# A change to a kernel

A Trainium2 kernel in raw Bass. Each change is traced through the code before it is run; then its result is given, and at the end why.

## The inputs

From the reference program:

~~~python
D_MODEL = 1024
BATCH = 1
SEQ = 1024
DEPTH = 1
GLA_HEADS = 4
GLA_DK = 64
GLA_DV = 128
GLA_RANK = 16
GLA_TAU = 16.0
GLA_CHUNK = 16
DIFF_HEADS = 4
DIFF_DH = 64
DIFF_DV = 2 * DIFF_DH
Q_BLOCK = 128
ALIBI_MAX_BIAS = 8.0
D_FF = 2816
EPS = 1e-6
N_BRANCH = 2
N_MOD = 9
GLA_KW = GLA_HEADS * GLA_DK
GLA_VW = GLA_HEADS * GLA_DV
DIFF_QW = DIFF_HEADS * 2 * DIFF_DH
DIFF_VW = DIFF_HEADS * DIFF_DV
IN_SIZES = (GLA_KW, GLA_KW, GLA_VW, GLA_VW, GLA_RANK, DIFF_QW, DIFF_QW, DIFF_VW, N_BRANCH * D_MODEL)
IN_COLS = GLA_KW * 2 + GLA_VW * 2 + GLA_RANK + DIFF_QW * 2 + DIFF_VW + N_BRANCH * D_MODEL
kernel_name = "hybrid_gla_diffattn_macaron_adaln"
_drawn_inputs = setup_inputs
def setup_inputs(seed: int = 0) -> dict:
    key = jax.random.key(seed)
    ks = jax.random.split(key, 24)
    L, D = DEPTH, D_MODEL
    nrm = jax.random.normal
    def gain(k, n):
        return 1.0 + 0.02 * nrm(k, (L, n), jnp.float32)
    return {
        "x": nrm(ks[0], (BATCH, SEQ, D), jnp.float32),
        "c": nrm(ks[1], (BATCH, D), jnp.float32),
        "w_ada": nrm(ks[2], (L, D, N_MOD * D), jnp.float32) * (0.5 * D ** -0.5),
        "b_ada": 0.02 * nrm(ks[3], (L, N_MOD * D), jnp.float32),
        "ffn1_norm": gain(ks[4], D),
        "ffn1_w_in": nrm(ks[5], (L, D, 2 * D_FF), jnp.float32) * D ** -0.5,
        "ffn1_w_out": nrm(ks[6], (L, D_FF, D), jnp.float32) * D_FF ** -0.5,
        "mix_norm": gain(ks[7], D),
        "w_in": nrm(ks[8], (L, D, IN_COLS), jnp.float32) * D ** -0.5,
        "gla_alpha_w2": nrm(ks[9], (L, GLA_RANK, GLA_KW), jnp.float32) * GLA_RANK ** -0.5,
        "gla_alpha_b": 0.1 * nrm(ks[10], (L, GLA_KW), jnp.float32),
        "gla_head_norm": gain(ks[11], GLA_DV),
        "diff_lq1": 0.1 * nrm(ks[12], (L, DIFF_DH), jnp.float32),
        "diff_lk1": 0.1 * nrm(ks[13], (L, DIFF_DH), jnp.float32),
        "diff_lq2": 0.1 * nrm(ks[14], (L, DIFF_DH), jnp.float32),
        "diff_lk2": 0.1 * nrm(ks[15], (L, DIFF_DH), jnp.float32),
        "diff_head_norm": gain(ks[16], DIFF_DV),
        "w_branch_a": nrm(ks[17], (L, GLA_VW, D), jnp.float32) * GLA_VW ** -0.5,
        "w_branch_b": nrm(ks[18], (L, DIFF_VW, D), jnp.float32) * DIFF_VW ** -0.5,
        "w_out": nrm(ks[19], (L, D, D), jnp.float32) * D ** -0.5,
        "ffn2_norm": gain(ks[20], D),
        "ffn2_w_in": nrm(ks[21], (L, D, 2 * D_FF), jnp.float32) * D ** -0.5,
        "ffn2_w_out": nrm(ks[22], (L, D_FF, D), jnp.float32) * D_FF ** -0.5,
        "final_norm": 1.0 + 0.02 * nrm(ks[23], (D,), jnp.float32),
    }
def setup_inputs(seed=0):
    import zlib
    import numpy as np
    out = dict(_drawn_inputs(seed))
    spreads = {}
    factors = {'b_ada': 2.951,
     'ffn1_norm': 8.0,
     'mix_norm': 8.0,
     'gla_alpha_b': 8.0,
     'gla_head_norm': 23.342,
     'diff_lq1': 7.387,
     'diff_lk1': 3.125,
     'diff_lq2': 64.0,
     'diff_lk2': 6.233,
     'diff_head_norm': 64.0,
     'ffn2_norm': 30.442,
     'final_norm': 8.42}
    for name, (base, spread) in spreads.items():
        noise = np.random.default_rng([zlib.crc32(name.encode()), seed]).standard_normal(out[name].shape)
        drawn = base * np.exp(spread * noise) if base else spread * noise
        out[name] = __import__('jax').numpy.asarray(drawn.astype(out[name].dtype))
    for name, factor in factors.items():
        out[name] = (out[name] * factor).astype(out[name].dtype)
    return out
~~~

## The kernel

This version passes the check below. Parts that the changes do not touch are left out, as marked.

~~~python
import numpy as np
import concourse.bass as bass
from concourse import mybir
from contextlib import ExitStack
F32 = mybir.dt.float32
F32R = mybir.dt.float32r
I32 = mybir.dt.int32
ALU = mybir.AluOpType
ACT = mybir.ActivationFunctionType
AX = mybir.AxisListType
P = 128
D = 1024
S = 1024
KT = D // P
TT = S // P
HALF = S // 2
D_FF = 2816
FT = D_FF // P
GROUPS = FT // 2
DOWN = 2 * KT
EPS = 1e-6
N_MOD = 9
# ... lines 23 to 25 left out
FFN_HS = 192
# ... lines 27 to 63 left out
def build_program(nc, a, out):
    ctx = ExitStack()
    with ctx:
        def sb(name, shape, dt=F32):
            return ctx.enter_context(nc.sbuf_tensor(name, shape, dt))
        def sem(name):
            return ctx.enter_context(nc.semaphore(name))
# ... lines 71 to 74 left out
        ident = sb("ident", [P, P])
        ones = sb("ones", [P, P])
        vec = sb("vec", [P, P])
        vecT = sb("vecT", [P, P])
        mod = sb("mod", [P, N_MOD * KT])
        scale_c = sb("scale_c", [P, 3, KT])
        gate_c = sb("gate_c", [P, 2, KT])
        dsh = sb("dsh", [P, 2, 4])
        c_act = sb("c_act", [P, KT])
# ... lines 84 to 89 left out
        def stage():
            return ExitStack()
        def at(st_, name, shape, dt=F32):
            return st_.enter_context(nc.sbuf_tensor(name, shape, dt))
# ... lines 94 to 104 stand in the diff
            at(st_, "pad_t4", [P, (48 + 8) * 1024 // 4])
            t4_raw = at(st_, "t4_raw", [P, 4, HALF])
        with stage() as st_:
            bufs = at(st_, "bufs", [P, 4, HALF])
            s1_raw = at(st_, "s1_raw", [P, HALF])
            ada_half = at(st_, "ada_half", [P, 2, HALF])
            ada_acc = at(st_, "ada_acc", [P, D])
# ... lines 112 to 121 left out
        u2_b, u3_b, g0_b, g1_b = [bufs[:, j, :] for j in range(4)]
# ... lines 123 to 150 left out
        B00, B10, B11, T4 = block_of(0, 0), block_of(0, 1), block_of(1, 1), (t4[:, 0], t4[:, 1])
        T3, T2, T1 = (t32[:, 0], t32[:, 1]), (t32[:, 2], t32[:, 3]), (t1[:, 0], t1[:, 1])
# ... lines 153 to 193 left out
        ps = [ctx.enter_context(nc.psum_tensor(f"ps{i}", [P, HALF], F32)) for i in range(8)]
        def fm(name):
            return vecT[:, ROWS[name][0]:ROWS[name][1]]
        vec_in = sem("vec_in")
        const_ready = sem("const_ready")
# ... lines 199 to 205 stand in the diff
        ada_used = sem("ada_used")
        half_in = [sem(f"half_in{j}") for j in range(2)]
        half_used = sem("half_used")
        dsh_ready = sem("dsh_ready")
        gate_ready = sem("gate_ready")
        hs_high = sem("hs_high")
        hs_ready = sem("hs_ready")
        hs_used = sem("hs_used")
        combined = sem("combined")
        classic_done = sem("classic_done")
# ... lines 216 to 222 left out
        ada_sum = sem("ada_sum")
        mod_ready = sem("mod_ready")
# ... lines 225 to 241 left out
        silu_ready = sem("silu_ready")
        prod_ready = sem("prod_ready")
# ... lines 244 to 246 left out
        acc_done = sem("acc_done")
# ... lines 248 to 401 left out
        def tile(t):
            return slice(t * P, (t + 1) * P)
# ... lines 404 to 410 left out
        def k_products(eng, t, c, levels):
            for l in levels:
# ... lines 413 to 420 stand in the diff
            return group_hs(f, g) + 11
        def down_hs(f, g):
            return group_hs(f, g + 1) + (0 if isinstance(g, int) and g == GROUPS - 1 else 7)
        def step(f, t, what):
            return STEPS * (f * (FT - CLASSIC) + t - CLASSIC) + what
# ... lines 426 to 435 left out
        def outs_before(f, g):
            return f * (14 * (GROUPS - 1) + 15) + 14 * g
        def out_count(f, g, i, last):
            return outs_before(f, g) + i + 1 - (1 if not last and i > 7 else 0)
# ... lines 440 to 448 stand in the diff
            hi, lo = {"T1": T1, "T2": T2, "T3": T3, "T4": T4}[what]
            return hi[:, i, :], lo[:, i, :]
        @block.sync
        def _(sp):
            def columns(u, w, c):
                if u < SLOTS:
                    sp.wait_ge(hs_ready, (188, 191, 192)[u])
                else:
                    sp.wait_ge(w_split, u - SLOTS + 1)
                sp.dma_start(w_raw[:, u % SLOTS, :].rearrange("p (k m) -> p k m", k=KT),
                             w[:, c].rearrange("(k p) m -> p k m", p=P)).then_inc(w_in_sem[u % SLOTS], 16)
            def ffn_columns(f, slot, c, freed):
                if freed is not None:
                    sp.wait_ge(hs_ready, freed)
                sp.dma_start(w_raw[:, slot, :].rearrange("p (k m) -> p k m", k=KT),
                             W_IN[f][:, c].rearrange("(k p) m -> p k m", p=P)).then_inc(w_in_sem[slot], 16)
            def gate_col(f, slot, t, freed):
                ffn_columns(f, slot, bass.ds(t * P, P), freed)
            def up_col(f, slot, t, freed):
                ffn_columns(f, slot, bass.ds(D_FF + t * P, P), freed)
            def out_rows(f, slot, t, freed):
                sp.wait_ge(hs_ready, freed)
# ... lines 471 to 481 stand in the diff
                sp.dma_start(ada_half[:, c, :], a["w_ada"][0][k * P:(k + 1) * P, bass.ds(m * D + c * HALF, HALF)]
                             ).then_inc(half_in[c], 16)
            def ffn(f):
                H = f * FFN_HS
# ... lines 486 to 488 left out
                    gate_col(f, 2, 1, None)
                else:
# ... lines 491 to 505 stand in the diff
                    ada_piece(3, 1)
                def body(g, m=None, more=True):
                    b = group_hs(f, g)
                    out_rows(f, 1, 2 * g - 1, b + 6)
                    gate_col(f, 2, 2 * g + 1, b + 7)
                    if m is not None:
                        ada_piece(m, 2)
                        ada_piece(m, 3)
                    up_col(f, 0, 2 * g + 1, b + 10)
                    if m is not None:
                        ada_piece(m, 4)
                    if more:
                        gate_col(f, 1, 2 * g + 2, b + 11)
                    else:
                        out_rows(f, 1, 2 * g, b + 11)
                    if m is not None:
                        for q in range(5, 12):
                            ada_piece(m, q)
                    if more:
                        up_col(f, 2, 2 * g + 2, b + 17)
                        out_rows(f, 0, 2 * g, b + 18)
                    else:
                        out_rows(f, 2, 2 * g + 1, b + 17)
                    if m is not None:
                        for q in range(12, 2 * KT):
                            ada_piece(m, q)
                        if not (isinstance(m, int) and m == N_MOD - 1):
                            ada_piece(m + 1, 0)
                            ada_piece(m + 1, 1)
                first = 1
                if f == 0:
                    first = N_MOD - 2
                    with sp.Fori(1, first - 1) as g:
                        body(g, g + 2)
                    body(first - 1, N_MOD - 1)
                with sp.Fori(first, GROUPS - 1) as g:
# ... lines 542 to 561 stand in the diff
                columns(u, w, slice(c, c + P))
            starts = [C_GA, C_GQ, C_GQ + P, C_GK, C_GK + P] + [C_GV + P * hd for hd in range(GLA_H)]
# ... lines 564 to 568 left out
            for u, c in enumerate(starts):
                mix_columns(u, W, c)
                if u == SLOTS - 1:
                    sp.wait_ge(acc_done, DOWN * GROUPS)
                    sp.dma_start(w2b[0:GLA_RANK, :], a["gla_alpha_w2"][0]).then_inc(w2_in, 16)
                    sp.dma_start(w2b[GLA_RANK:GLA_RANK + 1, :], a["gla_alpha_b"]).then_inc(w2_in, 16)
                    sp.dma_start(h_dram, h[:].rearrange("p k s -> p (k s)")).then_inc(spill, 16)
            for (what, br, i), u in BRANCH_UNIT.items():
                if what == "gate":
                    mix_columns(u, W, C_GATE + D * br + P * i)
                else:
                    wb = (a["w_branch_a"][0], a["w_branch_b"][0])[br]
                    n = MB + u
                    sp.wait_ge(w_split, n - SLOTS + 1)
# ... lines 583 to 597 left out
        def _(pool):
# ... lines 599 to 632 left out
            def split_unit(u):
                slot = u % SLOTS
                pool.wait_ge(w_in_sem[slot], 16 * mix_loads(u))
                if u < SLOTS:
                    pool.wait_ge(hs_used, FFN_HS - 4 + 2 * u)
                else:
                    pool.wait_ge(unit_done, u - SLOTS + 1)
                nc.gpsimd.tensor_scalar(w_hi[:, slot, :], w_raw[:, slot, :], 1.0, 0.0,
                                        ALU.mult, ALU.add).then_inc(w_high, 1)
# ... lines 642 to 647 left out
            def classic_unit(f, c):
# ... lines 649 to 655 stand in the diff
                                        ALU.mult, ALU.add).then_inc(hs_high, 2)
                pool.wait_ge(hs_high, f * FFN_HS + 2 * c + 2)
                nc.gpsimd.tensor_tensor(w_lo[:, slot, :], w_raw[:, slot, :], w_hi[:, slot, :].bitcast(F32),
                                        ALU.subtract).then_inc(hs_ready, 2)
            def split_hs(n, ring, src):
                pool.wait_ge(hs_used, n - HS_SLOTS + 1)
                pool.sem_inc(w_go, 1)
                hi, lo = w_hi[:, ring // 2, hs_cols(ring)], w_lo[:, ring // 2, hs_cols(ring)]
                nc.gpsimd.tensor_scalar(hi, src, 1.0, 0.0, ALU.mult, ALU.add).then_inc(hs_high, 1)
                pool.wait_ge(hs_high, n + 1)
                nc.gpsimd.tensor_tensor(lo, src, hi.bitcast(F32), ALU.subtract).then_inc(hs_ready, 1)
            def adds(n, first=0, last=2 * KT):
                for hf, k in SQUARES[n][first:last]:
# ... lines 669 to 674 left out
                    nc.gpsimd.tensor_tensor(rstd[n][hf], rstd[n][hf], sq_b[n][c % 2], ALU.add).then_inc(sq_used, 1)
# ... lines 676 to 707 left out
            def t_low(q, what, i):
                hi, lo = t_place(what, i)
                pool.wait_ge(thi_ready, thi_index(q, what, i))
                nc.gpsimd.tensor_tensor(lo, t_raw_place(what, i), hi.bitcast(F32), ALU.subtract).then_inc(tlo_pool, 1)
            def token_sums(q):
                pool.wait_ge(uhi_ready, piece(2 * q, 1, KT - 1) + 1)
                pool.wait_ge(un2_ready, piece(2 * q, 1, KT - 1) // 2 + 1)
                for i in (1, 3):
# ... lines 716 to 718 left out
                    pool.wait_ge(t_pool, t_index(q, "T1", i))
# ... lines 720 to 726 stand in the diff
                up = (gate + 1) % SLOTS
                g0, g1 = [w_raw[:, gate, j * HALF:(j + 1) * HALF] for j in range(2)]
                u0, u1 = [w_raw[:, up, j * HALF:(j + 1) * HALF] for j in range(2)]
                c = 4 * (f * (FT - CLASSIC) + t - CLASSIC)
                pool.wait_ge(w_in_sem[gate], 16 * loads[0])
                pool.wait_ge(w_in_sem[up], 16 * loads[1])
                split_hs(n, ring % HS_SLOTS, u0)
                nc.gpsimd.tensor_tensor(s1_raw[:], g0, g1, ALU.add).then_inc(combined, 1)
                nc.gpsimd.tensor_tensor(g0, u0, g0, ALU.subtract).then_inc(combined, 1)
                pool.wait_ge(combined, c + 2)
                nc.gpsimd.tensor_tensor(u0, s1_raw[:], u0, ALU.subtract).then_inc(combined, 1)
                pool.wait_ge(combined, c + 3)
                split_hs(n + 1, (ring + 1) % HS_SLOTS, u0)
                if midway is not None:
                    midway()
                split_hs(n + 2, (ring + 2) % HS_SLOTS, g0)
                split_hs(n + 3, (ring + 3) % HS_SLOTS, s1_raw[:])
                split_hs(n + 4, (ring + 4) % HS_SLOTS, u1)
                split_hs(n + 5, (ring + 5) % HS_SLOTS, g1)
                nc.gpsimd.tensor_tensor(u1, u1, u0, ALU.subtract).then_inc(combined, 1)
                pool.wait_ge(combined, c + 4)
                split_hs(n + 6, (ring + 6) % HS_SLOTS, u1)
            def out_tiles(n, ring, raw, loads):
                for j in range(2):
                    pool.wait_ge(w_in_sem[raw[j]], 16 * loads[j])
# ... lines 752 to 759 stand in the diff
                def body(g, midway=None):
                    b = group_hs(f, g)
                    l0 = f * (FFN_LOADS + MIX_LOADS) + 2 * g
                    fast_tile(f, 2 * g, b, 2, 1, (l0, l0), midway)
                    out_tiles(b + 7, 3, (0, 1), (l0 + 1, l0 + 1))
                    fast_tile(f, 2 * g + 1, b + 11, 1, 2, (l0 + 1, l0 + 2))
# ... lines 766 to 772 left out
            pool.wait_ge(mod_ready, N_MOD)
# ... lines 774 to 797 left out
        def _(act):
# ... lines 799 to 843 left out
            def t_high(q, what, i):
                done = t_pool if i % 2 else t_dve
                act.wait_ge(done, t_index(q, "T4" if what == "T2" else what, i))
                if what == "T3":
                    act.wait_ge(tlo_pool if i % 2 else tlo_dve, tlo_index(q, "T1", i))
# ... lines 849 to 869 stand in the diff
                for hf in range(2):
                    high(f, 1, 1, hf)
            def fast_tile(f, t, jj, n, freed):
                if not (isinstance(t, int) and t == CLASSIC):
                    act.wait_ge(tile_step, step(f, t - 1, PROD1))
                act.wait_ge(hs_used, n + 1)
                nc.scalar.activation(u2_b, ps[0][:], ACT.Copy).then_inc(p1_kept, 1)
                for hf, what in ((1, C11), (0, C10)):
                    act.wait_ge(tile_step, step(f, t, what))
                    g = (g0_b, g1_b)[hf]
                    nc.scalar.activation(g, g, ACT.Silu).then_inc(silu_ready, 1)
                act.wait_ge(hs_used, freed)
                for hf, what in ((0, PROD0), (1, PROD1)):
# ... lines 883 to 891 stand in the diff
                    fast_tile(f, 2 * g, 0, b, b + 11)
                    fast_tile(f, 2 * g + 1, 1, b + 11, b + 11)
                body(1)
                with act.Fori(2, GROUPS) as g:
                    body(g)
            def copy(out_, in_, done, scale=1.0):
                nc.scalar.activation(out_, in_, ACT.Copy, scale=scale).then_inc(done, 1)
            def mixer():
# ... lines 900 to 909 left out
                for b in range(4):
                    act.wait_ge(ez_ready, b + 1)
                    nc.scalar.activation(la_b[b], la_b[b], ACT.Ln, bias=ones[:, 0:1]).then_inc(lz_ready, 1)
# ... lines 913 to 1136 left out
            for i in range(2 * TT):
                hf, kg, t = i // 8, i // 4 % 2, 4 * (i // 8) + i % 4
                act.wait_ge(y_t, i + 1)
# ... lines 1140 to 1164 stand in the diff
                    dve.wait_ge(half_used, i - 1)
# ... lines 1166 to 1173 stand in the diff
                dve.wait_ge(mod_ready, m + 1)
                nc.vector.scalar_tensor_tensor(scale_c[:, n, :], mod[:, m * KT:(m + 1) * KT], 1.0, fm(g),
                                               ALU.add, ALU.mult).then_inc(scale_ready, 1)
            def out_residual(m, hf):
# ... lines 1178 to 1181 left out
                nc.vector.scalar_tensor_tensor(h[:, m, half(hf)], ps[2 * ((m + 1) % 4) + hf][:],
                                               mod[:, 5 * KT + m:5 * KT + m + 1], h[:, m, half(hf)],
                                               ALU.mult, ALU.add).then_inc(res_ready, 1)
            def norm(n):
                dve.wait_ge(scale_ready, n + 1)
                for i in range(2 * KT + 1):
# ... lines 1188 to 1198 left out
                    if i >= 1:
                        hf, k = by_half[i - 1]
                        if k % 2 == 0:
# ... lines 1202 to 1204 left out
                            nc.vector.scalar_tensor_tensor(lo, un_place(n, hf, k),
                                                           mod[:, 3 * n * KT + k:3 * n * KT + k + 1],
                                                           hi.bitcast(F32), ALU.add, ALU.subtract).then_inc(ulo_dve, 1)
            def t_low(q, what, i):
                hi, lo = t_place(what, i)
                dve.wait_ge(thi_ready, thi_index(q, what, i))
                nc.vector.tensor_tensor(lo, t_raw_place(what, i), hi.bitcast(F32), ALU.subtract).then_inc(tlo_dve, 1)
            def token_sums(q):
                sh = 6 * q * KT + 4
                nc.vector.tensor_tensor(dsh[:, q, :], mod[:, sh:sh + 4], mod[:, sh - 4:sh], ALU.subtract).then_inc(dsh_ready, 1)
# ... lines 1215 to 1217 left out
                for i in (0, 2):
# ... lines 1219 to 1221 left out
                    nc.vector.scalar_tensor_tensor(u01, u11, dsh[:, q, i:i + 1], u01, ALU.add,
                                                   ALU.subtract).then_inc(t_dve, 1)
                    dve.wait_ge(t_dve, t_index(q, "T1", i))
                    nc.vector.scalar_tensor_tensor(u11, u11, shift, u00, ALU.add, ALU.subtract).then_inc(t_dve, 1)
# ... lines 1226 to 1263 stand in the diff
                dve.wait_ge(hs_used, n + 2)
                nc.vector.tensor_tensor(u2_b, u2_b, ps[1][:], ALU.add).then_inc(tile_step, 1)
                piece_of()
                dve.wait_ge(tile_step, step(f, t, U2))
                dve.wait_ge(hs_used, n + 3)
                nc.vector.tensor_tensor(u3_b, u2_b, ps[3][:], ALU.add).then_inc(tile_step, 1)
                piece_of()
# ... lines 1271 to 1276 stand in the diff
                piece_of()
                dve.wait_ge(silu_ready, s_ + 2)
                nc.vector.tensor_tensor(g0_b, g0_b, ps[0][:], ALU.mult).then_inc(tile_step, 1)
                dve.wait_ge(hs_used, n + 7)
                nc.vector.tensor_tensor(u2_b, u2_b, ps[2][:], ALU.add).then_inc(tile_step, 1)
                dve.wait_ge(tile_step, step(f, t, C01))
                nc.vector.tensor_tensor(g1_b, g1_b, u2_b, ALU.mult).then_inc(tile_step, 1)
            def residual(f, g, last, piece_of):
                for i in range(2 * KT):
                    hf, m = ffn_place(g, i, last)
                    if i == DOWN - 1 or (i == 7 and not last):
                        dve.wait_ge(hs_used, down_hs(f, g) + (2 if i == 7 else 4))
                    else:
                        dve.wait_ge(out_done, out_count(f, g, i, last))
                    nc.vector.scalar_tensor_tensor(h[:, m, half(hf)], ps[4 + i % 4][:], gate_c[:, f, m:m + 1],
                                                   h[:, m, half(hf)], ALU.mult, ALU.add).then_inc(acc_done, 1)
# ... lines 1293 to 1298 stand in the diff
                    left = iter(range(2 * KT if m is not None else 0))
                    def piece_of():
                        q = next(left, None)
# ... lines 1302 to 1315 stand in the diff
                    fast_tile(f, 2 * g + 1, b + 11, piece_of)
                    for hf in range(2):
                        low(f, 2 * g + 1, 1, hf)
                    for q in range(2 * KT):
# ... lines 1320 to 1326 stand in the diff
                    body(first, True)
                    first += 1
                else:
                    body(1)
                with dve.Fori(first, GROUPS) as g:
# ... lines 1332 to 1339 left out
            def low_scaled(out_, x, scale, hi, done):
                nc.vector.scalar_tensor_tensor(out_, x, scale, hi.bitcast(F32), ALU.mult, ALU.subtract).then_inc(done, 1)
            def mixer():
# ... lines 1343 to 1563 left out
                for br in range(2):
# ... lines 1565 to 1567 left out
                    for m in range(KT):
# ... lines 1569 to 1574 left out
                        for hf in range(2):
# ... lines 1576 to 1582 left out
                            else:
                                nc.vector.tensor_tensor(sig_b[hf], sig_b[hf], product, ALU.mult).then_inc(gz_ready, 1)
                                dve.wait_ge(gz_ready, 2 * m + hf + 1)
                                nc.vector.tensor_tensor(z[m][:, half(hf)], z[m][:, half(hf)], sig_b[hf],
                                                        ALU.add).then_inc(zz_ready, 1)
# ... lines 1588 to 1601 left out
            nc.vector.tensor_scalar(lams[:, 5:6], lams[:, 4:5], -LAM_INIT, None, ALU.add).then_inc(lam_ready, 1)
            dve.wait_ge(vec_t, 1)
            nc.vector.tensor_copy(vecT[:, 0:N_ROWS], ps[7][:, 0:N_ROWS]).then_inc(vecT_ready, 1)
            dve.wait_ge(vecT_ready, 1)
            nc.vector.tensor_copy(gains[:, 0:1], fm("gla_head_norm")).then_inc(gains_ready, 1)
            nc.vector.tensor_scalar(gains[:, 1:2], fm("diff_head_norm"), 1.0 - LAM_INIT, None,
# ... lines 1608 to 1616 stand in the diff
            norm(0)
            ffn(0)
# ... lines 1619 to 1622 left out
            for hf in range(2):
                dve.wait_ge(rstd_ready, 6 + hf + 1)
                for k in range(KT):
                    s = slice(hf * HALF, (hf + 1) * HALF)
                    g0 = ROWS["final_norm"][0] + k
                    nc.vector.scalar_tensor_tensor(h[:, k, s], h[:, k, s], vecT[:, g0:g0 + 1], rstd[3][hf],
                                                   ALU.mult, ALU.mult).then_inc(y_ready, 1)
        @block.tensor
        def _(pe):
# ... lines 1632 to 1635 left out
            def mean_square(n, hf):
                pe.wait_ge(sq_used, half_added(n, hf))
                nc.tensor.matmul(ps[2 + hf][:], ones[:], rstd[n][hf], start=True, stop=True).then_inc(ms_done, 1)
            def first_units():
                for hf in range(2):
                    for i in range(2):
                        pe.wait_ge(w_split, i + 1)
                        for k in range(KT):
# ... lines 1644 to 1647 left out
                                       (u_hi[:, hf, k, :], u_lo[:, hf, k, :]), k == 0, k == KT - 1)
                            if (hf, i, k) == (0, 0, 0):
# ... lines 1650 to 1664 stand in the diff
                for k in range(KT):
                    if first is not None:
                        pe.wait_ge(made, first + 2 * k + 2)
                    c = slice(k * P, (k + 1) * P)
                    for w, u in ((w_hi, u_hi), (w_hi, u_lo), (w_lo, u_hi)):
                        for hf in range(2):
                            mm = nc.tensor.matmul(ps[bank + hf][:], w[:, slot, c], u[:, hf, k, :],
                                                  start=(k == 0 and u is u_hi and w is w_hi),
                                                  stop=(k == KT - 1 and w is w_lo))
                return mm
            def classic(f, t):
                n = 2 * f
                for hf in ((0, 1), (1, 0))[t]:
                    for i in range(2):
                        unit = 2 * t + i
                        pe.wait_ge(hs_ready, f * FFN_HS + 2 * unit + 2)
                        for k in range(KT):
                            if t == 0 and i == 0:
                                j = piece(n, hf, k)
                                pe.wait_ge(ulo_pool if k % 2 else ulo_dve, j // 2 + 1)
                            hi, lo = block_of(hf, k // 4)
                            mm = three(ps[4 - 4 * t + 2 * i + hf][:],
                                       (w_hi[:, unit % SLOTS, tile(k)], w_lo[:, unit % SLOTS, tile(k)]),
# ... lines 1688 to 1695 stand in the diff
                pe.wait_ge(hs_ready, n + 1)
# ... lines 1697 to 1704 left out
                mm.then_inc(hs_used, 1)
# ... lines 1706 to 1710 left out
            def fast_tile(f, t, n, ring, sums=None):
                fresh = isinstance(t, int) and t == CLASSIC
                if fresh:
                    pe.wait_ge(prod_ready, 4 * f + 4)
                else:
                    pe.wait_ge(tile_step, step(f, t - 1, PROD0))
                product(n, ring, B00, 0, True)
                if fresh:
                    sums_in(f, t, "T2")
                product(n + 1, ring + 1, T2, 1, True)
                if fresh:
                    sums_in(f, t, "T3")
                product(n + 2, ring + 2, T3, 3, True)
                if fresh:
                    sums_in(f, t, "T4")
                else:
                    pe.wait_ge(tile_step, step(f, t - 1, C01))
                product(n + 3, ring + 3, T1, 2, True)
                if sums is not None:
                    sums()
                k = f * (FT - CLASSIC) + t - CLASSIC
                pe.wait_ge(p1_kept, k + 1)
                product(n + 4, ring + 4, B10, 0, False)
                pe.wait_ge(tile_step, step(f, t, U3))
                product(n + 5, ring + 5, T4, 3, True)
                pe.wait_ge(tile_step, step(f, t, C11))
                product(n + 6, ring + 6, B11, 2, False)
            def down(f, g, n, ring, norm=None):
# ... lines 1739 to 1753 left out
                if not (isinstance(g, int) and g == 0):
                    pe.wait_ge(acc_done, 2 * KT * (f * GROUPS + g))
                pe.wait_ge(hlo_ready, 2 * (f * FT + 2 * g + 2))
                for i in range(2 * KT):
# ... lines 1758 to 1761 left out
                    if i >= 4:
                        pe.wait_ge(acc_done, 2 * KT * (f * GROUPS + g) + i - 3)
                    for j in range(1 if last and i < 4 else 0, 2):
                        mm = part(i, j)
                    if i == DOWN - 1:
                        mm.then_inc(hs_used, 4 if last else 2)
                    elif i == 7 and not last:
                        mm.then_inc(hs_used, 2)
                    else:
                        mm.then_inc(out_done, 1)
            def ffn(f):
                classic(f, 0)
                classic(f, 1)
# ... lines 1775 to 1782 stand in the diff
                        pe.wait_ge(mod_ready, g + 2)
                    down(f, g - 1, n + 7, 3)
# ... lines 1785 to 1791 stand in the diff
                else:
                    body(1)
                with pe.Fori(first, GROUPS) as g:
                    body(g)
# ... lines 1796 to 2095 left out
            nc.tensor.matmul(ps[6][:, 0:2], ones[0:1, :], lams[0:1, 0:2], start=True, stop=True).then_inc(lam_ps, 1)
            pe.wait_ge(vec_in, 16 * len(ROWS))
            nc.tensor.transpose(ps[7][:, 0:N_ROWS], vec[0:N_ROWS, :], ident[0:N_ROWS, 0:N_ROWS]).then_inc(vec_t, 1)
# ... lines 2099 to 2115 stand in the diff
            mean_square(3, 1)
            for i in range(2 * TT):
# ... lines 2118 to 2142 left out
~~~

## The check

Each version is built for the chip and then run in the instruction-level simulator with its race detector on. The run must end, and the outputs must be finite and agree with the reference within bounds. A version can fail by a data race, a semaphore race, a deadlock, NaN or inf, wrong values, a read of memory that it has not written, or a refusal by the build. The simulator fills memory that was never written with NaN and refuses most reads of bytes that still belong to an earlier tile. The race detector takes semaphore waits and drains, with what follows from them, as order. Queue order serves between TensorE's matmuls and transposes, except in the row-tile case below; on another engine it does not order a compute instruction's write after an earlier compute instruction's read, whatever the distance. It also counts as data races, when nothing orders them, two engines on one PSUM bank and 32-partition quadrant, reads included; two matmuls from different row tiles of one tiling mode into one bank and quadrant; and two Pool instructions in which different Q7 cores both read or both write the same 16 partitions, the cores being counted from each operand's start partition. A wait on an engine's compute instruction covers its earlier compute instructions. Most reads of SBUF or PSUM bytes last written under another tensor's name are refused, padding included.

## Change 1, to the kernel above

~~~diff
--- before.py
+++ after.py
@@ -94,11 +94,12 @@
         FRONT = 18 * 1024
         with stage() as st_:
             at(st_, "pad_pro", [P, FRONT // 4])
-            x_tile = [at(st_, f"x_tile{j}", [P, D])[:] for j in range(3)]
-            ada_full = at(st_, "ada_full", [P, KT, D])
-            ada_acc01 = [at(st_, f"ada_acc{j}", [P, D])[:] for j in range(2)]
+            x_tile = [at(st_, f"x_tile{j}", [P, D])[:] for j in range(TT)]
             lamv = at(st_, "lamv", [1, 4, DIFF_DH])
             lamj = at(st_, "lamj", [1, DIFF_DH])
+        with stage() as st_:
+            at(st_, "pad_ada", [P, (FRONT + 96 * 1024) // 4])
+            ada_full = at(st_, "ada_full", [P, KT, D])
         with stage() as st_:
             at(st_, "pad_un", [P, (FRONT + 32 * 1024) // 4])
             unf = at(st_, "unf", [P, 4, 4, HALF])
@@ -199,7 +200,7 @@
         vec_t = sem("vec_t")
         vecT_ready = sem("vecT_ready")
         c_ready = sem("c_ready")
-        x_in = [sem(f"x_in{j}") for j in range(3)]
+        x_in = [sem(f"x_in{j}") for j in range(TT)]
         x_t = sem("x_t")
         h_act = sem("h_act")
         ada_in = [sem(f"ada_in{j}") for j in range(KT)]
@@ -413,8 +414,10 @@
                 e = first_halves(ed[c][:, l * P:(l + 1) * P], l)
                 mult = eng.tensor_tensor(e, e, first_halves(gk[c][:, tile(t)], l), ALU.mult)
             return mult
-        def sum_bank(m):
-            return ps[6] if isinstance(m, int) and m == 1 else ps[7]
+        def sum_cols(m):
+            if isinstance(m, int) and m < 3:
+                return (ps[7][:, 0:KT], ps[6][:, KT:2 * KT], ps[0][:, 0:KT])[m]
+            return ps[7][:, 0:KT]
         def group_hs(f, g):
             return f * FFN_HS + 8 + 18 * (g - 1)
         def second_hs(f, g):
@@ -440,9 +443,9 @@
         def t_index(q, what, i):
             return 8 * q + 4 * (i // 2) + ("T1", "T3", "T2", "T4").index(what) + 1
         def tlo_index(q, what, i):
-            return 8 * q + 2 * ("T1", "T2", "T3", "T4").index(what) + i // 2 + 1
+            return 8 * q + 2 * ("T2", "T1", "T3", "T4").index(what) + i // 2 + 1
         def thi_index(q, what, i):
-            return 16 * q + 4 * ("T1", "T2", "T3", "T4").index(what) + i + 1
+            return 16 * q + 4 * ("T2", "T1", "T3", "T4").index(what) + i + 1
         def t_raw_place(what, i):
             return {"T1": unf[:, 0, i], "T3": unf[:, 1, i], "T2": unf[:, 3, i], "T4": t4_raw[:, i]}[what]
         def t_place(what, i):
@@ -471,11 +474,11 @@
                 sp.dma_start(w_raw[:, slot, :], W_OUT[f][bass.ds(t * P, P), :]).then_inc(w_in_sem[slot], 16)
             def ada_whole(m, k):
                 if m > 0:
-                    sp.wait_ge(ada_used, k + 1)
+                    sp.wait_ge(ada_used, KT * (m - 1) + k + 1)
                 sp.dma_start(ada_full[:, k, :], a["w_ada"][0][k * P:(k + 1) * P, m * D:(m + 1) * D]
                              ).then_inc(ada_in[k], 16)
             def ada_piece(m, q):
-                i = 2 * KT * (m - 2) + q
+                i = 2 * KT * (m - 3) + q
                 if not (isinstance(i, int) and i < 2):
                     sp.wait_ge(half_used, i - 1)
                 k, c = q // 2, q % 2
@@ -491,15 +494,12 @@
                     for r, load in enumerate((gate_col, up_col, gate_col)):
                         sp.wait_ge(w_split, MIX_UNITS - SLOTS + r + 1)
                         load(f, r, r // 2, None)
+                if f == 0:
+                    for k in range(KT):
+                        ada_whole(2, k)
                 up_col(f, 0, 1, H + 2)
-                if f == 0:
-                    ada_piece(2, 0)
-                    ada_piece(2, 1)
                 gate_col(f, 1, 2, H + 4)
                 up_col(f, 2, 2, H + 6)
-                if f == 0:
-                    for q in range(2, 2 * KT):
-                        ada_piece(2, q)
                 out_rows(f, 0, 0, H + 8)
                 if f == 0:
                     ada_piece(3, 0)
@@ -542,20 +542,16 @@
                     body(g)
                 body(GROUPS - 1, more=False)
             for t in range(TT):
-                if t >= 3:
-                    sp.wait_ge(x_t, 2 * (t - 3) + 2)
-                sp.dma_start(x_tile[t % 3], a["x"][0][t * P:(t + 1) * P, :]).then_inc(x_in[t % 3], 16)
-                if t == 2:
-                    for k in range(KT):
-                        ada_whole(0, k)
+                sp.dma_start(x_tile[t], a["x"][0][t * P:(t + 1) * P, :]).then_inc(x_in[t], 16)
                 if t == 1:
                     for j, name in enumerate(("diff_lq1", "diff_lk1", "diff_lq2", "diff_lk2")):
                         sp.dma_start(lamv[0:1, j, :], a[name]).then_inc(lam_in, 16)
                     for name, (r0, r1) in ROWS.items():
                         src = a[name] if name in ("final_norm",) else a[name][0]
                         sp.dma_start(vec[r0:r1, :], src.rearrange("(r c) -> r c", c=P)).then_inc(vec_in, 16)
-            for k in range(KT):
-                ada_whole(1, k)
+            for m in range(2):
+                for k in range(KT):
+                    ada_whole(m, k)
             ffn(0)
             W = a["w_in"][0]
             def mix_columns(u, w, c):
@@ -649,7 +645,7 @@
                 slot = c % SLOTS
                 pool.wait_ge(w_in_sem[slot], 16 * raw_loads(f, c))
                 if c == SLOTS:
-                    pool.wait_ge(hs_used, f * FFN_HS + 4)
+                    pool.wait_ge(hs_used, f * FFN_HS + 2)
                 elif f == 1:
                     pool.wait_ge(unit_done, MIX_UNITS - SLOTS + c + 1)
                 nc.gpsimd.tensor_scalar(w_hi[:, slot, :], w_raw[:, slot, :], 1.0, 0.0,
@@ -720,7 +716,7 @@
                     nc.gpsimd.tensor_tensor(u11, u11, u00, ALU.subtract).then_inc(t_pool, 1)
                     pool.wait_ge(t_pool, t_index(q, "T2", i))
                     nc.gpsimd.tensor_tensor(t4_raw[:, i], u10, u11, ALU.subtract).then_inc(t_pool, 1)
-                for what in ("T1", "T2", "T3"):
+                for what in ("T2", "T1", "T3"):
                     for i in (1, 3):
                         t_low(q, what, i)
             def fast_tile(f, t, n, ring, gate, loads, midway=None):
@@ -752,8 +748,10 @@
                 for i in range(4):
                     split_hs(n + i, (ring + i) % HS_SLOTS, w_raw[:, raw[i % 2], i // 2 * HALF:(i // 2 + 1) * HALF])
             def ffn(f):
+                classic_unit(f, 3)
+                if f == 0:
+                    pool.wait_ge(ada_used, 3 * KT)
                 token_sums(f)
-                classic_unit(f, 3)
                 def t4_lows():
                     for i in (1, 3):
                         t_low(f, "T4", i)
@@ -849,21 +847,29 @@
                 nc.scalar.activation(t_place(what, i)[0], t_raw_place(what, i), ACT.Copy).then_inc(thi_ready, 1)
             def high(f, t, jj, hf):
                 nc.scalar.activation(hid_hi[:, jj, half(hf)], (g0_b, g1_b)[hf], ACT.Copy).then_inc(hhi_ready, 1)
-            def classic_silu(f, t, hf, after):
-                act.wait_ge(classic_done, 6 * f + after)
+            def classic_silu(f, t, hf):
+                if (t, hf) in ((0, 0), (1, 1)):
+                    act.wait_ge(classic_done, 4 * f + 2 * t + 1)
+                else:
+                    act.wait_ge(hs_used, f * FFN_HS + 4 * t + 2)
                 nc.scalar.activation((g0_b, g1_b)[hf], ps[4 - 4 * t + hf][:], ACT.Silu).then_inc(silu_ready, 1)
             def classic(f):
-                classic_silu(f, 0, 0, 1)
-                classic_silu(f, 0, 1, 3)
+                def t_highs(what):
+                    for i in range(4):
+                        t_high(f, what, i)
+                t_highs("T2")
+                classic_silu(f, 0, 0)
+                classic_silu(f, 0, 1)
+                t_highs("T1")
                 for hf in range(2):
                     act.wait_ge(prod_ready, 4 * f + hf + 1)
                     high(f, 0, 0, hf)
+                t_highs("T3")
                 act.wait_ge(hlo_ready, 2 * FT * f + 2)
-                classic_silu(f, 1, 1, 4)
-                act.wait_ge(classic_done, 6 * f + 5)
-                for i in range(4):
-                    t_high(f, "T4", i)
-                classic_silu(f, 1, 0, 6)
+                classic_silu(f, 1, 1)
+                act.wait_ge(classic_done, 4 * f + 4)
+                t_highs("T4")
+                classic_silu(f, 1, 0)
                 act.wait_ge(tlo_dve, 8 * f + 8)
                 act.wait_ge(tlo_pool, 8 * f + 8)
                 act.wait_ge(prod_ready, 4 * f + 4)
@@ -883,9 +889,6 @@
                     act.wait_ge(tile_step, step(f, t, what))
                     high(f, t, jj, hf)
             def ffn(f):
-                for what in ("T1", "T2", "T3"):
-                    for i in range(4):
-                        t_high(f, what, i)
                 classic(f)
                 def body(g):
                     b = group_hs(f, g)
@@ -1140,25 +1143,14 @@
                 nc.scalar.activation(o_tile[t][:, half(kg)], ps[i % 4 + 4][:], ACT.Copy).then_inc(o_ready, 1)
         @block.vector
         def _(dve):
-            def chunk(m):
-                acc = ada_acc01[m]
-                for k in range(KT):
-                    dve.wait_ge(ada_in[k], 16 * (m + 1))
-                    if k == 0:
-                        nc.vector.tensor_scalar(acc, ada_full[:, 0, :], c_act[:, 0:1], None,
-                                                ALU.mult).then_inc(ada_used, 1)
-                    else:
-                        dve.wait_ge(ada_used, KT * m + k)
-                        nc.vector.scalar_tensor_tensor(acc, ada_full[:, k, :], c_act[:, k:k + 1],
-                                                       acc, ALU.mult, ALU.add).then_inc(ada_used, 1)
             def ada_piece(m, q):
-                i = 2 * KT * (m - 2) + q
+                i = 2 * KT * (m - 3) + q
                 k, c = q // 2, q % 2
                 acc = ada_acc[:, c * HALF:(c + 1) * HALF]
-                dve.wait_ge(half_in[c], 16 * (KT * (m - 2) + k + 1))
+                dve.wait_ge(half_in[c], 16 * (KT * (m - 3) + k + 1))
                 if q < 2:
-                    if not (isinstance(m, int) and m == 2):
-                        dve.wait_ge(ada_sum, m)
+                    if not (isinstance(m, int) and m == 3):
+                        dve.wait_ge(ada_sum, m - 3)
                     nc.vector.tensor_scalar(acc, ada_half[:, c, :], c_act[:, 0:1], None,
                                             ALU.mult).then_inc(half_used, 1)
                 else:
@@ -1166,8 +1158,11 @@
                     nc.vector.scalar_tensor_tensor(acc, ada_half[:, c, :], c_act[:, k:k + 1],
                                                    acc, ALU.mult, ALU.add).then_inc(half_used, 1)
             def chunk_out(m):
-                dve.wait_ge(ada_sum, m + 1)
-                nc.vector.tensor_tensor(mod[:, bass.ds(m * KT, KT)], sum_bank(m)[:, 0:KT], vecT[:, bass.ds(m * KT, KT)],
+                if isinstance(m, int) and m < 3:
+                    dve.wait_ge(ada_used, KT * (m + 1))
+                else:
+                    dve.wait_ge(ada_sum, m - 2)
+                nc.vector.tensor_tensor(mod[:, bass.ds(m * KT, KT)], sum_cols(m), vecT[:, bass.ds(m * KT, KT)],
                                         ALU.add).then_inc(mod_ready, 1)
             def scale(n, g):
                 m = 3 * n + 1
@@ -1226,38 +1221,35 @@
                     dve.wait_ge(t_dve, t_index(q, "T2", i))
                     nc.vector.scalar_tensor_tensor(t4_raw[:, i], u10, shift, u11, ALU.add,
                                                    ALU.subtract).then_inc(t_dve, 1)
-                for what in ("T1", "T2", "T3"):
-                    for i in (0, 2):
-                        t_low(q, what, i)
+            def t_lows(q, what):
+                for i in (0, 2):
+                    t_low(q, what, i)
             def low(f, t, jj, hf):
                 dve.wait_ge(hhi_ready, 2 * (f * FT + t) + hf + 1)
                 nc.vector.tensor_tensor(hid_lo[:, jj, half(hf)], (g0_b, g1_b)[hf],
                                         hid_hi[:, jj, half(hf)].bitcast(F32), ALU.subtract).then_inc(hlo_ready, 1)
-            def classic_prod(f, t, hf, nth):
+            def classic_prod(f, t, hf):
                 dve.wait_ge(silu_ready, 2 * FT * f + 2 * t + (hf if t == 0 else 1 - hf) + 1)
-                if nth < 4:
-                    dve.wait_ge(classic_done, 6 * f + nth)
+                if (t, hf) in ((0, 0), (1, 1)):
+                    dve.wait_ge(classic_done, 4 * f + 2 * t + 2)
                 else:
                     dve.wait_ge(hs_used, f * FFN_HS + 4 * t + 4)
                 g = (g0_b, g1_b)[hf]
                 nc.vector.tensor_tensor(g, g, ps[4 - 4 * t + 2 + hf][:], ALU.mult).then_inc(prod_ready, 1)
             def classic(f):
-                classic_prod(f, 0, 0, 2)
-                classic_prod(f, 0, 1, 4)
+                t_lows(f, "T2")
+                classic_prod(f, 0, 0)
+                classic_prod(f, 0, 1)
+                t_lows(f, "T1")
                 low(f, 0, 0, 0)
                 low(f, 0, 0, 1)
-                if f == 0:
-                    for q in range(2 * KT):
-                        ada_piece(2, q)
-                dve.wait_ge(classic_done, 6 * f + 5)
-                dve.wait_ge(silu_ready, 2 * FT * f + 3)
-                nc.vector.tensor_tensor(g1_b, g1_b, ps[3][:], ALU.mult).then_inc(prod_ready, 1)
-                for i in (0, 2):
-                    t_low(f, "T4", i)
-                classic_prod(f, 1, 0, 4)
+                t_lows(f, "T3")
+                classic_prod(f, 1, 1)
+                t_lows(f, "T4")
+                classic_prod(f, 1, 0)
                 low(f, 1, 1, 0)
                 low(f, 1, 1, 1)
-            def fast_tile(f, t, n, piece_of):
+            def fast_tile(f, t, n, piece_of, m=None):
                 k = f * (FT - CLASSIC) + t - CLASSIC
                 s_ = 2 * (f * FT + t)
                 dve.wait_ge(p1_kept, k + 1)
@@ -1271,6 +1263,8 @@
                 dve.wait_ge(tile_step, step(f, t, U3))
                 dve.wait_ge(hs_used, n + 4)
                 nc.vector.tensor_tensor(g1_b, u3_b, ps[2][:], ALU.add).then_inc(tile_step, 1)
+                if m is not None:
+                    chunk_out(m)
                 piece_of()
                 dve.wait_ge(hs_used, n + 6)
                 nc.vector.tensor_tensor(g0_b, u3_b, ps[3][:], ALU.add).then_inc(tile_step, 1)
@@ -1293,6 +1287,12 @@
                     if i % 3 == 2:
                         piece_of()
             def ffn(f):
+                if f == 0:
+                    chunk_out(2)
+                    dve.wait_ge(mod_ready, 3)
+                    nc.vector.tensor_scalar(gate_c[:, 0, :], mod[:, 2 * KT:3 * KT], 0.5, None,
+                                            ALU.mult).then_inc(gate_ready, 1)
+                    dve.wait_ge(gate_ready, 1)
                 token_sums(f)
                 classic(f)
                 def body(g, sums=False, m=None):
@@ -1302,14 +1302,7 @@
                         if q is not None:
                             ada_piece(m, q)
                     b = group_hs(f, g)
-                    fast_tile(f, 2 * g, b, piece_of)
-                    if sums:
-                        chunk_out(g + 1)
-                        dve.wait_ge(mod_ready, g + 2)
-                        if isinstance(g, int) and g == 1:
-                            nc.vector.tensor_scalar(gate_c[:, 0, :], mod[:, 2 * KT:3 * KT], 0.5, None,
-                                                    ALU.mult).then_inc(gate_ready, 1)
-                            dve.wait_ge(gate_ready, 1)
+                    fast_tile(f, 2 * g, b, piece_of, g + 1 if sums else None)
                     residual(f, g - 1, False, piece_of)
                     for hf in range(2):
                         low(f, 2 * g, 0, hf)
@@ -1320,7 +1313,7 @@
                         piece_of()
                 first = 2
                 if f == 0:
-                    body(1, True, 3)
+                    body(1, False, 3)
                     first = N_MOD - 2
                     with dve.Fori(2, first) as g:
                         body(g, True, g + 2)
@@ -1608,9 +1601,6 @@
                                     ALU.mult).then_inc(gains_ready, 1)
             dve.wait_ge(gains_ready, 2)
             dve.wait_ge(c_ready, 1)
-            chunk(0)
-            dve.wait_ge(x_t, 2 * TT)
-            chunk(1)
             chunk_out(0)
             chunk_out(1)
             scale(0, "ffn1_norm")
@@ -1650,15 +1640,16 @@
                                 mean_square(1, 1)
                         if hf == 1:
                             mm.then_inc(unit_done, 1)
+            def chunk_piece(m, k):
+                pe.wait_ge(ada_in[k], 16 * (m + 1))
+                for j in range(KT):
+                    mm = nc.tensor.matmul(sum_cols(m)[:, j:j + 1], ada_full[:, k, tile(j)], c_act[:, k:k + 1],
+                                          start=(k == 0), stop=(k == KT - 1), skip_group_check=True)
+                mm.then_inc(ada_used, 1)
             def column_sums(m):
-                if isinstance(m, int) and m < 2:
-                    pe.wait_ge(ada_used, (m + 1) * KT)
-                    acc = ada_acc01[m]
-                else:
-                    pe.wait_ge(half_used, 2 * KT * (m - 1))
-                    acc = ada_acc
+                pe.wait_ge(half_used, 2 * KT * (m - 2))
                 for j in range(KT):
-                    mm = nc.tensor.matmul(sum_bank(m)[:, j:j + 1], acc[:, tile(j)], ones[:, 0:1], start=True, stop=True)
+                    mm = nc.tensor.matmul(sum_cols(m)[:, j:j + 1], ada_acc[:, tile(j)], ones[:, 0:1], start=True, stop=True)
                 mm.then_inc(ada_sum, 1)
             def project(n, slot, bank, first=None, made=None):
                 pe.wait_ge(w_split, n + 1)
@@ -1688,8 +1679,13 @@
                                        (hi[:, k % 4, :], lo[:, k % 4, :]), k == 0, k == KT - 1)
                             if (t, hf, i, k) == (0, 0, 0, 3) and n == 2:
                                 mean_square(n, 1)
-                        if i == 1 and hf == (1, 0)[t]:
-                            mm.then_inc(hs_used, 4)
+                            if f == 0 and (t, hf, i) == (0, 0, 0) and k >= 2:
+                                chunk_piece(2, k - 2)
+                        if f == 0 and (t, hf, i) == (0, 0, 1):
+                            chunk_piece(2, KT - 2)
+                            chunk_piece(2, KT - 1)
+                        if hf == (1, 0)[t]:
+                            mm.then_inc(hs_used, 2)
                         else:
                             mm.then_inc(classic_done, 1)
             def product(n, ring, block, bank, first):
@@ -1775,8 +1771,7 @@
                 def body(g, sums=False):
                     n = group_hs(f, g)
                     def add_columns():
-                        if not (isinstance(g, int) and g == 1):
-                            pe.wait_ge(acc_done, DOWN * (f * GROUPS + g - 1))
+                        pe.wait_ge(acc_done, DOWN * (f * GROUPS + g - 1))
                         column_sums(g + 1)
                     fast_tile(f, 2 * g, n, 2, add_columns if sums else None)
                     if sums:
@@ -1785,7 +1780,7 @@
                     fast_tile(f, 2 * g + 1, n + 11, 1)
                 first = 2
                 if f == 0:
-                    body(1, True)
+                    body(1)
                     first = N_MOD - 1
                     with pe.Fori(2, first) as g:
                         body(g, True)
@@ -2099,17 +2094,20 @@
             for i in range(2 * TT):
                 t, k0 = i // 2, 4 * (i % 2)
                 if i % 2 == 0:
-                    pe.wait_ge(x_in[t % 3], 16 * (t // 3 + 1))
+                    pe.wait_ge(x_in[t], 16)
                 if i >= 4:
                     pe.wait_ge(h_act, i - 3)
                 for k in range(k0, k0 + 4):
                     mm = nc.tensor.transpose(ps[X_BANK[i % 4]][:, (k - k0) * P:(k - k0 + 1) * P],
-                                             x_tile[t % 3][:, k * P:(k + 1) * P], ident[:])
+                                             x_tile[t][:, k * P:(k + 1) * P], ident[:])
                 mm.then_inc(x_t, 1)
+            pe.wait_ge(c_ready, 1)
+            for k in range(KT):
+                chunk_piece(0, k)
             mean_square(0, 0)
-            column_sums(0)
+            for k in range(KT):
+                chunk_piece(1, k)
             mean_square(0, 1)
-            column_sums(1)
             ffn(0)
             mixer()
             ffn(1)
~~~

### Trace

1. Hunks in order.
   - Layout: `x_tile` becomes eight tiles, `ada_full` moves to `FRONT + 96 KiB`, `ada_acc01` goes.
   - `x_in` becomes eight semaphores.
   - `sum_cols` replaces `sum_bank`: m=0 uses ps[7] columns 0:8, m=1 uses ps[6] columns 8:16, m=2 uses ps[0] columns 0:8, later m use ps[7].
   - `thi_index` and `tlo_index` put T2 before T1.
   - SP: `ada_whole` serves m=2, pieces start at m=3, x loads lose their wait.
   - Pool: unit 3 waits for `hs_used` 2, is issued before `token_sums`, and `ada_used` 24 is awaited when f is 0.
   - ACT: silus and T highs are interleaved, with new `classic_done` and `hs_used` counts.
   - DVE: `chunk` is gone, `chunk_out` waits on `ada_used` or `ada_sum`, `chunk_out(2)` opens `ffn(0)`.
   - PE: `chunk_piece` accumulates modulation columns, chunk 2 goes inside `classic(0, 0)`, and `classic` increments change.

2. SBUF. The front tensors (`bufs` 8, `s1_raw` 2, `ada_half` 4, `ada_acc` 4 KiB) end at 18 KiB, which is `FRONT`. The eight x tiles take 18 to 50. `lamv` and `lamj` follow, under `unf` at 50 to 82. `pad_t4` is in the same stage as `unf`, so `t4_raw` is at 138 to 146. `ada_full` is at 114 to 146. Does chunk 2 still sit in `t4_raw` when it is written? Pool has `pool.wait_ge(ada_used, 3 * KT)` before `token_sums`, and DVE passes `dve.wait_ge(ada_used, KT * (m + 1))` with m=2, also 24. `t_high` waits for those sums, so the T places are written later too. What else lies in 114 to 138 is left out.

3. Loads. `ada_whole(1, k)` waits for `ada_used` k+1, and `ada_whole(2, k)` for 8+k+1. These are PE's counts for the same k in the previous chunk, since `chunk_piece` adds one per k. PE waits for `ada_in[k]` 16, 32, 48. All eight x loads have their own tile and semaphore, so 16 is right for each.

4. Do the new classic counts agree? Units in PE order:
   - (t0, hf0): `classic_done` 1, 2.
   - (t0, hf1): `hs_used` 2, 4.
   - (t1, hf1): `classic_done` 3, 4.
   - (t1, hf0): `hs_used` 6, 8.

   Silu asks 1, `hs_used` 2, 3, `hs_used` 6. The products ask 2, 4, 4, 8. Each matches. Pool unit 3 rewrites `w_hi` slot 0 at `hs_used` 2, after (t0, hf1, i0), the last user of unit 0.

5. Is there a cycle? Pool unit 3 waits only for PE's fifth-half work, and its load waits for `hs_ready` 2. ACT gives T2 highs, two silus, T1 highs, product highs, T3 highs, then waits for `hlo_ready` 2. DVE gives T2 lows, two products, T1 lows, two lows, T3 lows. Each wait points to something earlier on the other side: T3 highs need T1 lows, which precede `low`. Silu (1,1) needs both lows, which need only the product highs. No cycle appears.

6. Later chunks: `column_sums(3)` waits for `half_used` 16 and makes `ada_sum` 1; `chunk_out(3)` waits for 1. `ada_piece(4, 0)` waits for `ada_sum` 1. At m=8 the values are 96, 6 and 6. The counts agree.

7. `chunk_piece` in PSUM. The loop has k outside and j inside, with `start=(k == 0)`. For k=0, j=0 writes column 0 and sets its bit. Then j=1 starts as well. The Trainium skill's PSUM page says a starting matmul clears the written bits of the whole 2 KiB bank on the quadrants it writes, leaving data alone. So after j=7 only that one column's bit is set. For k=1, j=0 to 6 find clear bits and overwrite; j=7 adds. From k=2 all add.
   So seven of every eight columns lose rows 0 to 127 of `w_ada`, an eighth of the sum, in chunks 0, 1 and 2. `skip_group_check=True` only silences the group check. The values are finite and wrong: shift, scale and gate of the first FFN.

8. Banks of chunks 0 and 1. DVE reads ps[7] and ps[6] in `chunk_out(0)` and `chunk_out(1)`, before `scale` and `norm(0)`. The next PE write to ps[6] is in (t0, hf0, i1), after waits for `ulo_dve` from `norm(0)`, later on DVE. Those reads are ordered. The earlier ps[7] transpose is read by the `vecT` copy; PE waits for `c_ready`, whose producer is left out.

9. Bank of chunk 2. PE writes ps[0] columns 0:8 during (t0, hf0). DVE reads them in `chunk_out(2)`, after `ada_used` 24. `classic(0, 1)` writes `ps[4 - 4 * t + 2 * i + hf]`: at t=1, order hf 1 then 0, the banks are ps[1], ps[3], ps[0], ps[2]. So (1, 0, 0) starts a group over all of ps[0]. Does PE wait for the DVE read first?

10. PE's waits between `ada_used` 24 and that write, taken from the printed `classic`:
    - (0,1,0): `hs_ready` 2 and, for k 0 to 7, `ulo_pool` or `ulo_dve` of half 1. The `ulo_dve` increments are in `norm(0)`, before `chunk_out(2)` on DVE, so they cover nothing later.
    - (0,1,1): `hs_ready` 4. (1,1,0): 6. (1,1,1): 8. (1,0,0): 6 again.

    `hs_ready` comes from Pool. Units 0 to 2 have no printed wait on DVE's `chunk_out(2)`. Unit 3 waits for its load and `hs_used` 2, which is PE's own. The load waits for SP's `hs_ready` 2, after the `ada_whole(2, k)` waits on `ada_used`, again PE's. Pool's only wait near this point, `ada_used` 24, comes after unit 3 and is PE's too. `mean_square(n, 1)` runs only when n is 2.

11. Could something later on DVE be awaited? `mod_ready`, `gate_ready` and `prod_ready` are not waited for by PE before (1,0,0); `prod_ready` 4 is first awaited in `fast_tile`. So PE's write to ps[0] and DVE's read of `ps[0][:, 0:KT]` are unordered, at the same bytes and bank. A DVE delay of four units would make them collide, and the detector needs no actual collision. The missing order does not depend on the schedule.

12. Does ACT have the same trouble? The silu of ps[0] waits for `hs_used` 6, PE's own increment, and the product follows it. Those are ordered, and the fault is the modulation read alone.

13. Weighing. Two faults stand. The lost first term in step 7 would show at the output comparison as finite error. The unordered ps[0] access in steps 9 to 11 is reached inside the first FFN, and the race detector should meet it before any output is compared. The forecast is a data race, between `chunk_out(2)` on VectorE and the first-FFN `classic(0, 1)` write of ps[0] on TensorE, with wrong values next.

Verdict before the run: it fails with a data race (chance of passing: 4 in 100).

### Result

The version failed with a data race.

~~~text
PsumBankConflict: PSUM bank conflict (core 0): PE WRITE(ps0) and the earlier DVE READ(ps0) both use PSUM bank 0, partitions 0-31, and nothing orders them: the earlier instruction is DVE instruction #37 and engine PE is only synchronized with DVE instructions through #36.
Prior Instruction I-3905 : DVE TensorTensor wait:S[ada_used]>=24 out=[dt.float32@mod_set+16:[[72, 128], [1, 8]]] in=[dt.float32@ps0_set:[[512, 128], [1, 8]], dt.float32@vecT_set+16:[[128, 128], [1, 8]]] op=AluOpType.add  update:S[mod_ready]++1
Current Instruction I-7442 :  PE Matmult wait:S[hs_ready]>=6 out=[dt.float32@ps0_set:[[512, 128], [1, 512]]] in=[dt.float32r@b_low_set:[[8192, 128], [1, 512]], dt.float32r@w_hi_set+2048:[[3072, 128], [1, 128]]] start_tensor_calc=True stop_tensor_calc=False tile_size=(128, 128) tile_position=(0, 0) 
~~~

## Trying a fix

Steps 9 to 11 found it: DVE #37, I-3905, is `chunk_out(2)`; I-7442, `hs_ready` 6, is unit (1,0,0). PE needs `mod_ready` 3, that read's own increment, before `classic(f, 1)`. Step 7's start flag, repeated per column, is mended too.

~~~diff
--- before.py
+++ after.py
@@ -1645,5 +1645,5 @@
                 for j in range(KT):
                     mm = nc.tensor.matmul(sum_cols(m)[:, j:j + 1], ada_full[:, k, tile(j)], c_act[:, k:k + 1],
-                                          start=(k == 0), stop=(k == KT - 1), skip_group_check=True)
+                                          start=(k == 0 and j == 0), stop=(k == KT - 1), skip_group_check=True)
                 mm.then_inc(ada_used, 1)
             def column_sums(m):
@@ -1768,4 +1768,6 @@
             def ffn(f):
                 classic(f, 0)
+                if f == 0:
+                    pe.wait_ge(mod_ready, 3)
                 classic(f, 1)
                 def body(g, sums=False):
~~~

The wait orders the ps[0] read before unit (1,0,0). It cannot close a cycle: `chunk_out(2)` needs only `ada_used` 24, which PE gives inside `classic(0, 0)`. One start per chunk clears the bank's bits; the other seven columns then overwrite at k 0 and add afterwards. The likely remaining risk is a later fault hidden by this early stop, in the reordered T places or in left-out lines. Passing is more likely than not. Chance of passing: 80 in 100.

The patched version passed the check.

The pass confirms that the ps[0] race is gone and no fault caught by the check remains; the patched version was not run on a chip. The patch cures the fault, but orders more than needed: (1,1,0) and (1,1,1) use ps[1] and ps[3], yet wait too. A wait inside `classic`, just before (1,0,0) when f is 0, would leave those two units free. The start hunk was not tested alone; it rests on step 7's rule.

## Why change 1 failed

The Trainium skill's PSUM page decides it: two engines must not use one bank and quadrant unordered. On a chip a real overlap raises `PSUM_COLLISION` with wrong read data, and a late read would find the overwritten bank; not run. Before the change `sum_bank` put chunk 2 in ps[7], and PE waited for `mod_ready` g + 2 ahead of `down`, so the read was covered.

The trace in hindsight. The forecast before the run was right. Steps 9 to 11 decided it and hold: the ps[0] overlap, then the list of PE's waits, none covering `chunk_out(2)`.

Step 5 is false where it says "Pool unit 3 waits only for PE's fifth-half work". `hs_used` 2 comes after (0, 1, 0), the third of eight unit groups, and Pool also waits on `w_in_sem[slot]`, as the printed `classic_unit` shows.

Step 7's second fault stands by the PSUM page, and the patched version starts only at `k == 0 and j == 0`. No run shows its wrong values, because the race ended the failing run first.

Steps 2 and 8 rested partly on left-out lines: the layout from 114 to 138 KiB and the producer of `c_ready`. The patched version leaves both as they stood in the failing version, and its pass settles them for the simulator.

To carry over. When a change moves a result that another engine reads into a PSUM bank and quadrant that a later group also uses, list the waits on the engine that next writes there and find one that covers the reader's own instruction, directly or through another engine. When several columns of one bank and quadrant accumulate at the same time, set `start` only on the first matmul issued there, or zero the region first and set it on none.
